# A change to a kernel

A Trainium2 kernel in Tile. Each change is traced through the code before it is run; then its result is given, and at the end why.

## The inputs

From the reference program:

~~~python
D_MODEL = 2048
BATCH = 1
SEQ = 256
DEPTH = 1
BLOCK = 128
N_BRANCH = 4
BRANCH_W = D_MODEL // 4
A_HEADS = 4
A_HD = BRANCH_W // (2 * A_HEADS)
B_WIDTH = BRANCH_W
B_BLOCKS = 8
B_CONV = 4
B_C = 8.0
C_HEADS = 4
C_HD = BRANCH_W // C_HEADS
D_HEADS = 8
D_KV = 2
D_GROUP = D_HEADS // D_KV
D_HD = BRANCH_W // D_HEADS
WINDOW = 128
D_FF = -(-8 * D_MODEL // (3 * 256)) * 256
IN_SIZES = (
    2 * A_HEADS * A_HD, 2 * A_HEADS * A_HD, 2 * A_HEADS * A_HD,
    B_WIDTH, B_WIDTH,
    C_HEADS * C_HD, C_HEADS * C_HD, C_HEADS * C_HD, C_HEADS,
    D_HEADS * D_HD, D_KV * D_HD, D_KV * D_HD,
    N_BRANCH * D_MODEL,
)
IN_COLS = sum(IN_SIZES)
RMS_EPS = 1e-6
NEG_INF = -1e30
kernel_name = 'hybrid_gated_diff_rglru_fox_swa_block'
_drawn_inputs = setup_inputs
def setup_inputs(seed: int = 0) -> dict:
    key = jax.random.key(seed)
    ks = jax.random.split(key, 26)
    f32 = jnp.float32
    def nrm(k, shape, scale):
        return jax.random.normal(k, shape, f32) * scale
    bw = B_WIDTH // B_BLOCKS
    a8 = jax.random.uniform(ks[15], (DEPTH, B_WIDTH), f32, 0.9, 0.999)
    a0 = a8 ** (1.0 / B_C)
    return {
        'x': nrm(ks[0], (BATCH, SEQ, D_MODEL), 1.0),
        'norm_mix': 1.0 + nrm(ks[1], (DEPTH, D_MODEL), 0.02),
        'w_in': nrm(ks[2], (DEPTH, D_MODEL, IN_COLS), D_MODEL ** -0.5),
        'b_gate': nrm(ks[3], (DEPTH, N_BRANCH * D_MODEL), 0.02),
        'diff_lq1': nrm(ks[4], (DEPTH, A_HD), 0.1),
        'diff_lk1': nrm(ks[5], (DEPTH, A_HD), 0.1),
        'diff_lq2': nrm(ks[6], (DEPTH, A_HD), 0.1),
        'diff_lk2': nrm(ks[7], (DEPTH, A_HD), 0.1),
        'diff_subln': 1.0 + nrm(ks[8], (DEPTH, 2 * A_HD), 0.02),
        'lru_conv_w': nrm(ks[9], (DEPTH, B_CONV, B_WIDTH), B_CONV ** -0.5),
        'lru_conv_b': nrm(ks[10], (DEPTH, B_WIDTH), 0.02),
        'lru_wa': nrm(ks[11], (DEPTH, B_BLOCKS, bw, bw), bw ** -0.5),
        'lru_ba': nrm(ks[12], (DEPTH, B_WIDTH), 0.02),
        'lru_wx': nrm(ks[13], (DEPTH, B_BLOCKS, bw, bw), bw ** -0.5),
        'lru_bx': nrm(ks[14], (DEPTH, B_WIDTH), 0.02),
        'lru_lambda': jnp.log(a0) - jnp.log1p(-a0),
        'fox_b_f': 2.0 + nrm(ks[16], (DEPTH, C_HEADS), 0.5),
        'swa_sinks': nrm(ks[17], (DEPTH, D_HEADS), 0.5),
        'w_branch': nrm(ks[18], (DEPTH, N_BRANCH, BRANCH_W, D_MODEL), BRANCH_W ** -0.5),
        'w_out': nrm(ks[19], (DEPTH, D_MODEL, D_MODEL), D_MODEL ** -0.5),
        'norm_ffn': 1.0 + nrm(ks[20], (DEPTH, D_MODEL), 0.02),
        'w_ffn_gate': nrm(ks[21], (DEPTH, D_MODEL, D_FF), D_MODEL ** -0.5),
        'w_ffn_up': nrm(ks[22], (DEPTH, D_MODEL, D_FF), D_MODEL ** -0.5),
        'w_ffn_down': nrm(ks[23], (DEPTH, D_FF, D_MODEL), D_FF ** -0.5),
        'norm_final': 1.0 + nrm(ks[24], (D_MODEL,), 0.02),
    }
def setup_inputs(seed=0):
    import zlib
    import numpy as np
    out = dict(_drawn_inputs(seed))
    spreads = {}
    factors = {'norm_mix': 2.989,
     'b_gate': 8.0,
     'diff_lk1': 4.223,
     'diff_lq2': 4.431,
     'diff_subln': 19.555,
     'lru_ba': 22.145,
     'lru_bx': 46.198,
     'swa_sinks': 44.648,
     'norm_ffn': 4.325,
     'norm_final': 22.847,
     'lru_conv_b': 4.82}
    for name, (base, spread) in spreads.items():
        noise = np.random.default_rng([zlib.crc32(name.encode()), seed]).standard_normal(out[name].shape)
        drawn = base * np.exp(spread * noise) if base else spread * noise
        out[name] = jnp.asarray(drawn.astype(out[name].dtype))
    for name, factor in factors.items():
        out[name] = (out[name] * factor).astype(out[name].dtype)
    return out
~~~

## The kernel

This version passes the check below.

~~~python
from contextlib import ExitStack
import concourse.bass as bass
import concourse.tile as tile
from concourse import mybir
from concourse.masks import make_identity
from concourse._compat import with_exitstack
F32 = mybir.dt.float32
F32R = mybir.dt.float32r
AF = mybir.ActivationFunctionType
ALU = mybir.AluOpType
AX = mybir.AxisListType
P = 128
S = 256
D = 2048
NKT = D // P
DFF = 5632
NFT = DFF // P
NEG = -1.0e30
EPS = 1.0e-6
LAM_INIT = 0.2
C_AQ, C_AK, C_AV, C_BX, C_BG, C_CQ, C_CK, C_CV, C_CF, C_GZ = (
    0, 512, 1024, 1536, 2048, 2560, 3072, 3584, 4096, 4868)
W_CF = 772
@with_exitstack
def hybrid_block_kernel(
    ctx: ExitStack,
    tc: tile.TileContext,
    x, norm_mix, w_in, b_gate, diff_lq1, diff_lk1, diff_lq2, diff_lk2, diff_subln,
    lru_conv_w, lru_conv_b, lru_wa, lru_ba, lru_wx, lru_bx, lru_lambda,
    fox_b_f, swa_sinks, w_branch, w_out, norm_ffn, w_ffn_gate, w_ffn_up, w_ffn_down,
    norm_final, out,
):
    nc = tc.nc
    x = x[0]
    out = out[0]
    w_in = w_in[0]
    w_branch = w_branch[0]
    w_out = w_out[0]
    w_fg = w_ffn_gate[0]
    w_fu = w_ffn_up[0]
    w_fd = w_ffn_down[0]
    const = ctx.enter_context(tc.tile_pool(name="const", bufs=1))
    small = ctx.enter_context(tc.tile_pool(name="small", bufs=2))
    wp = ctx.enter_context(tc.tile_pool(name="wp", bufs=4))
    uv = ctx.enter_context(tc.tile_pool(name="uv", bufs=1))
    psa = ctx.enter_context(tc.tile_pool(name="psa", bufs=2, space=bass.MemoryType.PSUM))
    psb = ctx.enter_context(tc.tile_pool(name="psb", bufs=4, space=bass.MemoryType.PSUM))
    def act(o, i, f=AF.Copy, **kw):
        return nc.scalar.activation(o, i, f, **kw)
    def tt(o, a, b, op, eng=None):
        return (eng or nc.vector).tensor_tensor(out=o, in0=a, in1=b, op=op)
    def ts(o, a, s1, s2, op0, op1=None):
        if op1 is None:
            return nc.vector.tensor_scalar(out=o, in0=a, scalar1=s1, scalar2=None, op0=op0)
        return nc.vector.tensor_scalar(out=o, in0=a, scalar1=s1, scalar2=s2, op0=op0, op1=op1)
    def stt(o, a, s, b, op0, op1, **kw):
        return nc.vector.scalar_tensor_tensor(out=o, in0=a, scalar=s, in1=b, op0=op0, op1=op1, **kw)
    def bank():
        return psb.tile([P, 512], F32, tag="ps", name="ps")
    def rd(t):
        return t.bitcast(F32)
    ident = const.tile([P, P], F32, name="ident")
    pg = const.tile([NKT, P], F32, name="pg")
    nc.scalar.dma_start(pg, norm_mix[0].rearrange("(k p) -> k p", p=P))
    make_identity(nc, ident)
    mhalf = const.tile([P, 8], F32, name="mhalf")
    nc.vector.memset(mhalf, -0.5)
    warm = const.tile([P, 8], F32, name="warm")
    act(warm, mhalf, AF.Square)
    def rsqrt(o, ms, n, scale=None):
        t = ms if scale is None else small.tile([P, n], F32, tag=f"rq_t{n}", name="rq_t")
        y = small.tile([P, n], F32, tag=f"rq_y{n}", name="rq_y")
        z = small.tile([P, n], F32, tag=f"rq_z{n}", name="rq_z")
        if scale is not None:
            ts(t, ms, scale, EPS, ALU.mult, ALU.add)
        tt(y, t, mhalf[:, :n], ALU.pow, nc.gpsimd)
        tt(z, y, y, ALU.mult)
        tt(z, z, t, ALU.mult)
        ts(z, z, -0.5, 1.5, ALU.mult, ALU.add)
        tt(o, y, z, ALU.mult)
    def log1p_series(o, e, n):
        t = small.tile([P, n], F32, tag=f"lp_t{n}", name="lp_t")
        z2 = small.tile([P, n], F32, tag=f"lp_z{n}", name="lp_z2")
        acc = small.tile([P, n], F32, tag=f"lp_a{n}", name="lp_a")
        ts(t, e, 2.0, None, ALU.add)
        nc.vector.reciprocal(t, t)
        tt(t, t, e, ALU.mult)
        tt(z2, t, t, ALU.mult)
        ts(acc, z2, 2.0 / 17.0, 2.0 / 15.0, ALU.mult, ALU.add)
        for k in (13, 11, 9, 7, 5, 3, 1):
            tt(acc, acc, z2, ALU.mult)
            ts(acc, acc, 2.0 / k, None, ALU.add)
        tt(o, acc, t, ALU.mult)
    def wpiece(src, nk, n, pin=False):
        raw = wp.tile([P, nk, n], F32, tag="raw", name="raw", bufs=5)
        nc.sync.dma_start(raw, src.rearrange("(k p) n -> p k n", p=P))
        hi = wp.tile([P, nk, n], F32R, tag="whi", name="whi")
        lo = wp.tile([P, nk, n], F32R, tag="wlo", name="wlo")
        ins = (act(hi, raw), tt(lo, raw, rd(hi), ALU.subtract))
        if pin:
            for i in ins:
                tc.keep_in_program_order(i)
        return hi, lo
    def mm3(acc, xh, xl, kt, t, wh, wl, first, last, pin=False):
        a = xh[:, kt, t * P:(t + 1) * P]
        b = xl[:, kt, t * P:(t + 1) * P]
        for x_, w_, st, sp_ in ((a, wh, first, False), (a, wl, False, False), (b, wh, False, last)):
            m = nc.tensor.matmul(acc, x_, w_, start=st, stop=sp_)
            if pin:
                tc.keep_in_program_order(m)
    later = []
    parity = [0]
    def chunk(w, xh, xl, nkt, at=4, tail=0):
        parity[0] ^= 1
        accs = [psa.tile([P, 512], F32, tag=f"acc{parity[0]}", name="acc") for _ in range(2)]
        rest = []
        for k0 in range(0, nkt, 2):
            if k0 == at:
                while later:
                    later.pop(0)()
            hi, lo = wpiece(w[k0 * P:(k0 + 2) * P, :], 2, 512)
            for j in range(2):
                kt = k0 + j
                for t in range(2):
                    if t and kt >= nkt - tail:
                        rest.append((kt, hi[:, j, :], lo[:, j, :]))
                        continue
                    mm3(accs[t], xh, xl, kt, t, hi[:, j, :], lo[:, j, :], kt == 0, kt == nkt - 1,
                        pin=kt >= nkt - tail)
        for kt, h, lo in rest:
            mm3(accs[1], xh, xl, kt, 1, h, lo, kt == 0, kt == nkt - 1, pin=True)
        return accs
    def trans_bank(nat, c0, nblk):
        pt = bank()
        for i in range(nblk):
            for t in range(2):
                nc.tensor.transpose(pt[:, i * S + t * P:i * S + (t + 1) * P],
                                    nat[:, t, (c0 + i) * P:(c0 + i + 1) * P], ident)
        return pt
    def to_T(nat, th, tl, kt0, nblk=4, c0=0, gcol=None, pin=False):
        for i in range(0, nblk, 2):
            pt = trans_bank(nat, c0 + i, 2)
            if gcol is None:
                h = th[:, kt0 + i:kt0 + i + 2, :].rearrange("p a b -> p (a b)")
                lo = tl[:, kt0 + i:kt0 + i + 2, :].rearrange("p a b -> p (a b)")
                act(h, pt)
                tt(lo, pt, rd(h), ALU.subtract)
            else:
                for j in range(2):
                    g = gcol(i + j)
                    ins = (act(th[:, kt0 + i + j, :], pt[:, j * S:(j + 1) * S], scale=g),
                           stt(tl[:, kt0 + i + j, :], pt[:, j * S:(j + 1) * S], g,
                               rd(th[:, kt0 + i + j, :]), ALU.mult, ALU.subtract))
                    if pin:
                        for m in ins:
                            tc.keep_in_program_order(m)
    y12 = ExitStack()
    yp = y12.enter_context(tc.tile_pool(name="yp", bufs=1))
    gx = ExitStack()
    gp = gx.enter_context(tc.tile_pool(name="gp", bufs=2, side="right"))
    att = ExitStack()
    ap_ = att.enter_context(tc.tile_pool(name="attn", bufs=1, side="right"))
    uth = uv.tile([P, NKT, S], F32R, tag="th", name="uth")
    utl = uv.tile([P, NKT, S], F32R, tag="tl", name="utl")
    zb = const.tile([P, 512], mybir.dt.bfloat16, name="zb")
    nc.vector.memset(zb, 0.0)
    warm_ps = bank()
    def pe_warm(n):
        for _ in range(n):
            tc.keep_in_program_order(nc.tensor.matmul(warm_ps, zb[:, :P], zb, start=True, stop=True))
    pe_warm(6)
    ptg = bank()
    nc.tensor.transpose(ptg[:, :NKT], pg, ident[:NKT, :NKT])
    gmix = const.tile([P, NKT], F32, name="gmix")
    nc.vector.tensor_copy(gmix, ptg[:, :NKT])
    ss = small.tile([P, 2, 4], F32, name="ss")
    xq_tiles = []
    accd = [psa.tile([P, 512], F32, tag=f"acc{1 - i // 2}", name="acc") for i in range(4)]
    n1 = W_CF - 512
    def x_load(kt):
        if kt % 4 == 0:
            xq_tiles.append(gp.tile([P, 2, 512], F32, tag="gate" if kt % 8 else "mixed", name="xq"))
        c0 = kt % 4 * P
        nc.sync.dma_start(xq_tiles[-1][:, :, c0:c0 + S],
                          x[:, kt * P:(kt + 2) * P].rearrange("(t p) n -> p t n", p=P))
    def x_trans(kt):
        pt = trans_bank(xq_tiles[kt // 4], kt % 4, 1)[:, :S]
        g = gmix[:, kt:kt + 1]
        tc.keep_in_program_order(act(uth[:, kt, :], pt, scale=g))
        tc.keep_in_program_order(stt(utl[:, kt, :], pt, g, rd(uth[:, kt, :]), ALU.mult, ALU.subtract))
    x_load(0)
    x_trans(0)
    pe_warm(3)
    for kt in range(NKT):
        hi, lo = wpiece(w_in[kt * P:(kt + 1) * P, C_CF:C_CF + W_CF], 1, W_CF, pin=True)
        if kt == 1:
            x_load(2)
        elif kt % 2 == 0 and 2 <= kt < NKT - 2:
            x_load(kt + 2)
        if kt < NKT - 1:
            x_trans(kt + 1)
        for t in range(2):
            mm3(accd[t][:, :n1], uth, utl, kt, t, hi[:, 0, :n1], lo[:, 0, :n1], kt == 0, kt == NKT - 1)
        for t in range(2):
            mm3(accd[2 + t], uth, utl, kt, t, hi[:, 0, n1:], lo[:, 0, n1:], kt == 0, kt == NKT - 1)
        if kt % 4 in (1, 2):
            junk = ap_.tile([P, 512], F32, tag="junk", name="junk")
            q, t = kt // 4, kt % 4 - 1
            tc.keep_in_program_order(act(junk, xq_tiles[q][:, t, :], AF.Square, accum_out=ss[:, t, q:q + 1]))
    pr = ap_.tile([P, P], F32, name="pr")
    nc.gpsimd.memset(pr, 0.0)
    nc.gpsimd.dma_start(pr[0:16, :], norm_ffn[0].rearrange("(k p) -> k p", p=P))
    nc.gpsimd.dma_start(pr[16:32, :], lru_conv_w[0].rearrange("k (j p) -> (k j) p", p=P))
    nc.gpsimd.dma_start(pr[32:36, :], lru_conv_b[0].rearrange("(j p) -> j p", p=P))
    nc.gpsimd.dma_start(pr[36:40, :], lru_ba[0].rearrange("(j p) -> j p", p=P))
    nc.gpsimd.dma_start(pr[40:44, :], lru_bx[0].rearrange("(j p) -> j p", p=P))
    nc.gpsimd.dma_start(pr[44:48, :], lru_lambda[0].rearrange("(j p) -> j p", p=P))
    nc.gpsimd.dma_start(pr[48:49, :], diff_subln)
    ptp = bank()
    nc.tensor.transpose(ptp[:, :P], pr, ident)
    prm = const.tile([P, 64], F32, name="prm")
    nc.vector.tensor_copy(prm, ptp[:, :64])
    gffn = prm[:, 0:16]
    gsub = small.tile([P, 1], F32, name="gsub", bufs=1)
    ts(gsub, prm[:, 48:49], 1.0 - LAM_INIT, None, ALU.mult)
    wab = ap_.tile([P, 4, P], F32, name="wab")
    wxb = ap_.tile([P, 4, P], F32, name="wxb")
    for wt, src in ((wab, lru_wa), (wxb, lru_wx)):
        nc.gpsimd.memset(wt, 0.0)
        v = src[0].rearrange("(j two) c d -> two c j d", two=2)
        nc.gpsimd.dma_start(wt[0:64, :, 0:64], v[0])
        nc.gpsimd.dma_start(wt[64:128, :, 64:128], v[1])
    sinks = ap_.tile([P, 8], F32, name="sinks")
    nc.gpsimd.dma_start(sinks, swa_sinks[0].partition_broadcast(P))
    foxb = ap_.tile([P, 4], F32, name="foxb")
    nc.gpsimd.dma_start(foxb, fox_b_f[0].partition_broadcast(P))
    dl = ap_.tile([P, 4, 64], F32, name="dl")
    for i, v in enumerate((diff_lq1, diff_lq2, diff_lk1, diff_lk2)):
        nc.gpsimd.dma_start(dl[:, i, :], v[0].partition_broadcast(P))
    nba = ap_.tile([P, S], F32, name="nba")
    nc.gpsimd.iota(nba, pattern=[[1, S]], base=-P, channel_multiplier=-1,
                   allow_small_or_imprecise_dtypes=True)
    nc.gpsimd.affine_select(out=nba, in_=nba, pattern=[[-1, S]], compare_op=ALU.is_ge,
                            fill=NEG, base=P, channel_multiplier=1)
    nbd = ap_.tile([P, S], F32, name="nbd")
    nc.gpsimd.affine_select(out=nbd, in_=nba, pattern=[[1, S]], compare_op=ALU.is_ge,
                            fill=NEG, base=-1, channel_multiplier=-1)
    cmask = ap_.tile([P, S], F32, name="cmask")
    nc.gpsimd.memset(cmask, 0.0)
    nc.gpsimd.affine_select(out=cmask, in_=cmask, pattern=[[-1, S]], compare_op=ALU.is_ge,
                            fill=NEG, base=P, channel_multiplier=1)
    tri = ap_.tile([P, S], F32, name="tri")
    nc.gpsimd.memset(tri, 1.0)
    nc.gpsimd.affine_select(out=tri, in_=tri, pattern=[[1, S]], compare_op=ALU.is_ge,
                            fill=0.0, base=0, channel_multiplier=-1)
    hmask = ap_.tile([P, 2], F32, name="hmask")
    nc.gpsimd.memset(hmask, 1.0)
    nc.gpsimd.affine_select(out=hmask[:, 0:1], in_=hmask[:, 0:1], pattern=[[0, 1]], compare_op=ALU.is_ge,
                            fill=0.0, base=63, channel_multiplier=-1)
    nc.gpsimd.affine_select(out=hmask[:, 1:2], in_=hmask[:, 1:2], pattern=[[0, 1]], compare_op=ALU.is_ge,
                            fill=0.0, base=-64, channel_multiplier=1)
    ms = small.tile([P, 2], F32, name="ms", bufs=1)
    nc.vector.tensor_reduce(out=ms, in_=ss, axis=AX.X, op=ALU.add)
    rstd = const.tile([P, 2], F32, name="rstd")
    rsqrt(rstd, ms, 2, 1.0 / D)
    rstd8 = const.tile([P, 2], F32, name="rstd8")
    ts(rstd8, rstd, 0.125, None, ALU.mult)
    rstdc = const.tile([P, 2], F32, name="rstdc")
    ts(rstdc, rstd, float(P) ** -0.5, None, ALU.mult)
    def evac_nat(accs, r, tag="nat"):
        t4 = ap_.tile([P, 2, 512], F32, tag=tag, name="nat4", bufs=3 if tag == "nat" else None)
        act(t4[:, 0, :], accs[0], scale=r[:, 0:1])
        ts(t4[:, 1, :], accs[1], r[:, 1:2], None, ALU.mult)
        return t4
    def t4tile(name):
        return ap_.tile([P, 4, S], F32, tag="t4", name=name, bufs=6)
    def qT_of(nat, name):
        qT = t4tile(name)
        for i in (0, 2):
            pt = trans_bank(nat, i, 2)
            act(qT[:, i:i + 2, :].rearrange("p a b -> p (a b)"), pt)
        return qT
    def y_out(yn, n, gcol=None):
        yh = yp.tile([P, 4, S], F32R, tag=f"yh{n}", name="yh")
        yl = yp.tile([P, 4, S], F32R, tag=f"yl{n}", name="yl")
        to_T(yn, yh, yl, 0, gcol=gcol)
        return yh, yl
    def softmax_T(pw, nkt):
        pt = bank()
        for i in range(2):
            for kt in range(nkt):
                nc.tensor.transpose(pt[:, (i * nkt + kt) * P:(i * nkt + kt + 1) * P],
                                    pw[:, i, kt * P:(kt + 1) * P], ident)
        wT = ap_.tile([P, 2, 2 * P], F32, tag="wT", name="wT", bufs=2)
        act(wT[:, :, :nkt * P], pt[:, :2 * nkt * P].rearrange("p (a b) -> p a b", a=2))
        return wT
    cfx = ap_.tile([P, 2, 4], F32, name="cfx")
    dqn = ap_.tile([P, 2, 512], F32, tag="nat", name="dqn", bufs=3)
    dkd = ap_.tile([P, 2, 2, 2, 64], F32, name="dkd")
    dvn = ap_.tile([P, 2, P], F32, name="dvn")
    for t in range(2):
        act(dqn[:, t, 0:256], accd[t][:, 4:260], scale=rstd8[:, t:t + 1])
        stt(cfx[:, t, :], accd[t][:, 0:4], rstd[:, t:t + 1], foxb, ALU.mult, ALU.add)
        ts(dqn[:, t, 256:512], accd[2 + t][:, 0:256], rstd8[:, t:t + 1], None, ALU.mult)
        kk = accd[2 + t][:, 256:384].rearrange("p (g d) -> p g d", g=2)
        for d2 in range(2):
            act(dkd[:, t, :, d2, :], kk, scale=rstd[:, t:t + 1])
        ts(dvn[:, t, :], accd[2 + t][:, 384:512], rstd[:, t:t + 1], None, ALU.mult)
    def branch_D():
        qT = qT_of(dqn, "dqT")
        kp = t4tile("dkp").rearrange("p (g h) s -> p g h s", g=2)
        for g in range(2):
            pt = bank()
            for t in range(2):
                nc.tensor.transpose(pt[:, t * P:(t + 1) * P],
                                    dkd[:, t, g].rearrange("p a b -> p (a b)"), ident)
            act(kp[:, g, 0, :], pt[:, :S], scale=hmask[:, 0:1])
            ts(kp[:, g, 1, :], pt[:, :S], hmask[:, 1:2], None, ALU.mult)
        nsink = ap_.tile([P, 8], F32, name="nsink")
        tc.keep_in_program_order(ts(nsink, sinks, -1.0, None, ALU.mult))
        yn = ap_.tile([P, 2, 512], F32, tag="nat", name="ynD", bufs=3)
        for qb in range(2):
            nk = (qb + 1) * P
            nkt = qb + 1
            bias = nbd if qb else nbd[:, P:S]
            py = bank()
            den = small.tile([P, 8], F32, tag="den", name="den")
            for j in range(4):
                g = j // 2
                pl = bank()
                nc.tensor.matmul(pl[:, :2 * nk], qT[:, j, qb * P:(qb + 1) * P], kp[:, g, :, 0:nk],
                                 start=True, stop=True)
                L = ap_.tile([P, 2, S], F32, tag="L", name="L", bufs=4)[:, :, :nk]
                for hf in range(2):
                    stt(L[:, hf, :], bias, 2.0 ** -(2 * j + hf + 1), pl[:, hf * nk:(hf + 1) * nk],
                        ALU.mult, ALU.add)
                nm = small.tile([P, 2], F32, tag="nm", name="nm")
                nc.vector.tensor_reduce(out=nm, in_=L, axis=AX.X, op=ALU.max, negate=True)
                tt(nm, nm, nsink[:, 2 * j:2 * j + 2], ALU.min)
                sd = small.tile([P, 2], F32, tag="sd", name="sd")
                tt(sd, sinks[:, 2 * j:2 * j + 2], nm, ALU.add)
                act(sd, sd, AF.Exp)
                sm = small.tile([P, 2], F32, tag="sm", name="sm")
                for hf in range(2):
                    act(L[:, hf, :], L[:, hf, :], AF.Exp, bias=nm[:, hf:hf + 1], accum_out=sm[:, hf:hf + 1])
                tt(den[:, 2 * j:2 * j + 2], sm, sd, ALU.add)
                wT = softmax_T(L, nkt)
                for hf in range(2):
                    for kt in range(nkt):
                        nc.tensor.matmul(py[:, (2 * j + hf) * 64:(2 * j + hf + 1) * 64],
                                         wT[:, hf, kt * P:(kt + 1) * P], dvn[:, kt, g * 64:(g + 1) * 64],
                                         start=(kt == 0), stop=(kt == nkt - 1))
            nc.vector.reciprocal(den, den)
            tt(yn[:, qb, :].rearrange("p (h d) -> p h d", h=8), py.rearrange("p (h d) -> p h d", h=8),
               den.unsqueeze(2).to_broadcast([P, 8, 64]), ALU.mult)
        return y_out(yn, 3)
    yD = branch_D()
    acc_bx = chunk(w_in[:, C_BX:C_BX + 512], uth, utl, NKT)
    bxn = evac_nat(acc_bx, rstd)
    def to_ch(nat, dst):
        for i in (0, 2):
            pt = trans_bank(nat, i, 2)
            act(dst[:, i:i + 2], pt.rearrange("p (a b) -> p a b", a=2))
    xbp = ap_.tile([P, 4, S + 3], F32, name="xbp")
    nc.gpsimd.memset(xbp[:, :, 0:3], 0.0)
    to_ch(bxn, xbp[:, :, 3:S + 3])
    xc = t4tile("xc")
    for j in range(4):
        ts(xc[:, j, :], xbp[:, j, 0:S], prm[:, 16 + j:17 + j], prm[:, 32 + j:33 + j], ALU.mult, ALU.add)
        for k in range(1, 4):
            stt(xc[:, j, :], xbp[:, j, k:k + S], prm[:, 16 + 4 * k + j:17 + 4 * k + j], xc[:, j, :],
                ALU.mult, ALU.add)
    sp = small.tile([P, 4], F32, name="sp", bufs=1)
    nl = small.tile([P, 4], F32, name="nl", bufs=1)
    lamc = prm[:, 44:48]
    ts(nl, lamc, -1.0, None, ALU.mult)
    tt(sp, nl, lamc, ALU.min)
    act(sp, sp, AF.Exp)
    log1p_series(sp, sp, 4)
    stt(sp, nl, 0.0, sp, ALU.max, ALU.add)
    nsp8 = small.tile([P, 4], F32, name="nsp8", bufs=1)
    ts(nsp8, sp, -8.0, None, ALU.mult)
    ts(sp, sp, 8.0, None, ALU.mult)
    rr = t4tile("rr")
    ii = t4tile("ii")
    for dst, wt, b0 in ((rr, wab, 36), (ii, wxb, 40)):
        for j0 in (0, 2):
            pt = bank()
            for j in (j0, j0 + 1):
                nc.tensor.matmul(pt[:, (j - j0) * S:(j - j0 + 1) * S], wt[:, j, :], xc[:, j, :],
                                 start=True, stop=True)
            for j in (j0, j0 + 1):
                act(dst[:, j, :], pt[:, (j - j0) * S:(j - j0 + 1) * S], AF.Sigmoid,
                    bias=prm[:, b0 + j:b0 + j + 1])
    aa = t4tile("aa")
    for j in range(4):
        act(aa[:, j, :], rr[:, j, :], AF.Exp, scale=nsp8[:, j:j + 1])
        act(rr[:, j, :], rr[:, j, :], AF.Tanh, scale=sp[:, j:j + 1])
    f4 = lambda t: t.rearrange("p a b -> p (a b)")
    tt(f4(ii), f4(ii), f4(xc), ALU.mult, nc.gpsimd)
    q4 = t4tile("q4")
    tt(f4(q4), f4(aa), f4(aa), ALU.mult, nc.gpsimd)
    stt(f4(q4), f4(q4), 1.0, f4(rr), ALU.add, ALU.mult)
    act(f4(q4), f4(q4), AF.Sqrt)
    tt(f4(q4), f4(q4), f4(ii), ALU.mult, nc.gpsimd)
    hh = t4tile("hh")
    for j in range(4):
        nc.vector.tensor_tensor_scan(hh[:, j, :], aa[:, j, :], q4[:, j, :], 0.0, ALU.mult, ALU.add)
    acc_bg = chunk(w_in[:, C_BG:C_BG + 512], uth, utl, NKT)
    bgn = evac_nat(acc_bg, rstd)
    gb = t4tile("gb")
    to_ch(bgn, gb)
    act(f4(gb), f4(gb), AF.Gelu_apprx_tanh)
    tt(f4(gb), f4(gb), f4(hh), ALU.mult, nc.gpsimd)
    yBh = yp.tile([P, 4, S], F32R, tag="yh1", name="yh")
    yBl = yp.tile([P, 4, S], F32R, tag="yl1", name="yl")
    act(f4(yBh), f4(gb))
    tt(f4(yBl), f4(gb), rd(f4(yBh)), ALU.subtract)
    nlf = small.tile([P, 8], F32, name="nlf", bufs=1)
    cx = cfx.rearrange("p a b -> p (a b)")
    cneg = small.tile([P, 8], F32, name="cneg", bufs=1)
    ts(cneg, cx, -1.0, None, ALU.mult)
    tt(nlf, cneg, cx, ALU.min)
    act(nlf, nlf, AF.Exp)
    log1p_series(nlf, nlf, 8)
    stt(nlf, cneg, 0.0, nlf, ALU.max, ALU.add)
    nlb = t4tile("nlb").rearrange("p a (b c) -> p (a b) c", c=P)
    nc.gpsimd.tensor_copy(nlb, nlf.unsqueeze(2).to_broadcast([P, 8, P]))
    pcq = bank()
    nc.tensor.matmul(pcq[:, 0:4], tri[:, 0:P], nlf[:, 0:4], start=True, stop=True)
    nc.tensor.matmul(pcq[:, 4:8], tri[:, P:S], nlf[:, 0:4], start=True, stop=False)
    nc.tensor.matmul(pcq[:, 4:8], tri[:, 0:P], nlf[:, 4:8], start=False, stop=True)
    ncq = small.tile([P, 8], F32, name="ncq", bufs=1)
    nc.vector.tensor_copy(ncq, pcq[:, 0:8])
    acc = chunk(w_in[:, C_CQ:C_CQ + 512], uth, utl, NKT)
    cqT = qT_of(evac_nat(acc, rstdc), "cqT")
    acc = chunk(w_in[:, C_CK:C_CK + 512], uth, utl, NKT)
    ckT = qT_of(evac_nat(acc, rstd), "ckT")
    acc = chunk(w_in[:, C_CV:C_CV + 512], uth, utl, NKT)
    cvn = evac_nat(acc, rstd)
    def branch_C():
        yn = ap_.tile([P, 2, 512], F32, tag="nat", name="ynC", bufs=3)
        for qb in range(2):
            nk = (qb + 1) * P
            nkt = qb + 1
            bias = cmask if qb else cmask[:, P:S]
            py = bank()
            sm = small.tile([P, 4], F32, tag="smc", name="smc")
            for j in range(2):
                L = ap_.tile([P, 2, S], F32, tag="L", name="L", bufs=4)[:, :, :nk]
                pl = bank()
                for hf in range(2):
                    h = 2 * j + hf
                    o = pl[:, hf * S:hf * S + nk]
                    nc.tensor.matmul(o, cqT[:, h, qb * P:(qb + 1) * P], ckT[:, h, 0:nk],
                                     start=True, stop=False)
                    nc.tensor.matmul(o, nlb[:, h, :], tri[:, 0:nk], start=False, stop=(qb == 0))
                    if qb:
                        nc.tensor.matmul(pl[:, hf * S + P:(hf + 1) * S], nlb[:, 4 + h, :], tri[:, 0:P],
                                         start=False, stop=True)
                    stt(L[:, hf, :], o, ncq[:, 4 * qb + h:4 * qb + h + 1], bias, ALU.subtract, ALU.add)
                nm = small.tile([P, 2], F32, tag="nm", name="nm")
                nc.vector.tensor_reduce(out=nm, in_=L, axis=AX.X, op=ALU.max, negate=True)
                for hf in range(2):
                    act(L[:, hf, :], L[:, hf, :], AF.Exp, bias=nm[:, hf:hf + 1],
                        accum_out=sm[:, 2 * j + hf:2 * j + hf + 1])
                wT = softmax_T(L, nkt)
                for hf in range(2):
                    h = 2 * j + hf
                    for kt in range(nkt):
                        nc.tensor.matmul(py[:, h * P:(h + 1) * P], wT[:, hf, kt * P:(kt + 1) * P],
                                         cvn[:, kt, h * P:(h + 1) * P], start=(kt == 0), stop=(kt == nkt - 1))
            nc.vector.reciprocal(sm, sm)
            tt(yn[:, qb, :].rearrange("p (h d) -> p h d", h=4), py.rearrange("p (h d) -> p h d", h=4),
               sm.unsqueeze(2).to_broadcast([P, 4, P]), ALU.mult)
        return y_out(yn, 2)
    yC = branch_C()
    lamt = small.tile([P, 4], F32, name="lamt", bufs=1)
    tt(dl[:, 0:2, :], dl[:, 0:2, :], dl[:, 2:4, :], ALU.mult)
    nc.vector.tensor_reduce(out=lamt[:, 0:2], in_=dl[:, 0:2, :], axis=AX.X, op=ALU.add)
    act(lamt[:, 0:2], lamt[:, 0:2], AF.Exp)
    tt(lamt[:, 2:3], lamt[:, 1:2], lamt[:, 0:1], ALU.subtract)
    ts(lamt[:, 2:3], lamt[:, 2:3], LAM_INIT, None, ALU.subtract)
    acc = chunk(w_in[:, C_AQ:C_AQ + 512], uth, utl, NKT)
    aqT = qT_of(evac_nat(acc, rstd8), "aqT")
    acc = chunk(w_in[:, C_AK:C_AK + 512], uth, utl, NKT)
    akn = evac_nat(acc, rstd)
    akp = [t4tile("akp").rearrange("p (a b) c -> p a b c", a=2) for _ in range(2)]
    for i in (0, 2):
        pt = trans_bank(akn, i, 2)
        pv = pt.rearrange("p (a b) -> p a b", a=2)
        act(akp[i // 2][:, :, 0, :], pv, scale=hmask[:, 0:1])
        ts(akp[i // 2][:, :, 1, :], pv, hmask[:, 1:2], None, ALU.mult)
    acc = chunk(w_in[:, C_AV:C_AV + 512], uth, utl, NKT)
    avn = evac_nat(acc, rstd)
    def branch_A():
        yn = ap_.tile([P, 2, 512], F32, tag="nat", name="ynA", bufs=3)
        for qb in range(2):
            nk = (qb + 1) * P
            nkt = qb + 1
            bias = nba if qb else nba[:, P:S]
            py = bank()
            sm = small.tile([P, 4, 2], F32, tag="sma", name="sma")
            rc = small.tile([P, 4], F32, tag="rca", name="rca")
            for j in range(2):
                W = ap_.tile([P, 2, S], F32, tag="L", name="W", bufs=4)[:, :, :nk]
                for hf in range(2):
                    h = 2 * j + hf
                    pl = bank()
                    nc.tensor.matmul(pl[:, :2 * nk], aqT[:, h, qb * P:(qb + 1) * P], akp[j][:, hf, :, 0:nk],
                                     start=True, stop=True)
                    L = ap_.tile([P, 2, S], F32, tag="L", name="L", bufs=4)[:, :, :nk]
                    stt(L, bias.unsqueeze(1).to_broadcast([P, 2, nk]), 2.0 ** -(2 * (h + 1)),
                        pl[:, :2 * nk].rearrange("p (a b) -> p a b", a=2), ALU.mult, ALU.add)
                    nm = small.tile([P, 2], F32, tag="nm", name="nm")
                    nc.vector.tensor_reduce(out=nm, in_=L, axis=AX.X, op=ALU.max, negate=True)
                    for m in range(2):
                        act(L[:, m, :], L[:, m, :], AF.Exp, bias=nm[:, m:m + 1], accum_out=sm[:, h, m:m + 1])
                    nc.vector.reciprocal(rc[:, h:h + 1], sm[:, h, 1:2])
                    stt(rc[:, h:h + 1], sm[:, h, 0:1], lamt[:, 2:3], rc[:, h:h + 1], ALU.mult, ALU.mult)
                    stt(W[:, hf, :], L[:, 1, :], rc[:, h:h + 1], L[:, 0, :], ALU.mult, ALU.add)
                wT = softmax_T(W, nkt)
                for hf in range(2):
                    h = 2 * j + hf
                    for kt in range(nkt):
                        nc.tensor.matmul(py[:, h * P:(h + 1) * P], wT[:, hf, kt * P:(kt + 1) * P],
                                         avn[:, kt, h * P:(h + 1) * P], start=(kt == 0), stop=(kt == nkt - 1))
            r0 = small.tile([P, 4], F32, tag="r0a", name="r0a")
            nc.vector.reciprocal(r0, sm[:, :, 0])
            y4 = yn[:, qb, :].rearrange("p (h d) -> p h d", h=4)
            tt(y4, py.rearrange("p (h d) -> p h d", h=4), r0.unsqueeze(2).to_broadcast([P, 4, P]), ALU.mult)
            sq = ap_.tile([P, 512], F32, tag="junk", name="sqa")
            tt(sq, yn[:, qb, :], yn[:, qb, :], ALU.mult, nc.gpsimd)
            m4 = small.tile([P, 4], F32, tag="m4", name="m4")
            nc.vector.tensor_reduce(out=m4, in_=sq.rearrange("p (h d) -> p h d", h=4), axis=AX.X, op=ALU.add)
            rsqrt(r0, m4, 4, 1.0 / P)
            tt(y4, y4, r0.unsqueeze(2).to_broadcast([P, 4, P]), ALU.mult)
        return y_out(yn, 0, gcol=lambda i: gsub)
    yA = branch_A()
    att.close()
    mx = ExitStack()
    mxp = mx.enter_context(tc.tile_pool(name="mxp", bufs=1, side="right"))
    mth = mxp.tile([P, NKT, S], F32R, name="mth")
    mtl = mxp.tile([P, NKT, S], F32R, name="mtl")
    ys = {0: yA, 1: (yBh, yBl), 2: yC, 3: yD}
    units = [(0, 1), (0, 3), (0, 2), (1, 1), (1, 3), (0, 0), (1, 2), (1, 0)]
    units += [(c, n) for c in (2, 3) for n in (1, 3, 2, 0)]
    mixed_of = {}
    for c, n in units:
        if n == 1:
            mixed_of[c] = gp.tile([P, 2, 512], F32, tag="mixed", name="mixed")
        mixed = mixed_of[c]
        col = n * D + c * 512
        bb = gp.tile([P, 512], F32, tag="bb", name="bb")
        nc.gpsimd.dma_start(bb, b_gate[0, col:col + 512].partition_broadcast(P))
        ag = chunk(w_in[:, C_GZ + col:C_GZ + col + 512], uth, utl, NKT)
        gate = gp.tile([P, 2, 512], F32, tag="gate", name="gate")
        for t in range(2):
            stt(gate[:, t, :], ag[t], rstd[:, t:t + 1], bb, ALU.mult, ALU.add)
        act(gate, gate, AF.Sigmoid)
        pp = chunk(w_branch[n, :, c * 512:(c + 1) * 512], ys[n][0], ys[n][1], 4)
        for t in range(2):
            if n == 1:
                tt(mixed[:, t, :], gate[:, t, :], pp[t], ALU.mult)
            else:
                tt(gate[:, t, :], gate[:, t, :], pp[t], ALU.mult)
                tt(mixed[:, t, :], mixed[:, t, :], gate[:, t, :], ALU.add, nc.gpsimd)
        if n == 0:
            later.append(lambda m=mixed, c=c: to_T(m, mth, mtl, 4 * c))
    y12.close()
    hp = ctx.enter_context(tc.tile_pool(name="hp", bufs=1))
    hn = hp.tile([P, 2, D], F32, name="hn")
    fp = ctx.enter_context(tc.tile_pool(name="fp", bufs=2))
    vth = uv.tile([P, NKT, S], F32R, tag="th", name="vth")
    vtl = uv.tile([P, NKT, S], F32R, tag="tl", name="vtl")
    ss2 = small.tile([P, 2, 4], F32, name="ss2", bufs=1)
    def sumsq(dst, src):
        junk = fp.tile([P, 512], F32, tag="junk", name="junk2", bufs=1)
        act(junk, src, AF.Square, accum_out=dst)
    for c in range(4):
        cs = slice(c * 512, (c + 1) * 512)
        nc.sync.dma_start(hn[:, :, cs], x[:, cs].rearrange("(t p) n -> p t n", p=P))
        acc = chunk(w_out[:, cs], mth, mtl, NKT)
        for t in range(2):
            tt(hn[:, t, cs], hn[:, t, cs], acc[t], ALU.add)
        later.append(lambda c=c, cs=cs: to_T(hn[:, :, cs], vth, vtl, 4 * c,
                                             gcol=lambda i: gffn[:, 4 * c + i:4 * c + i + 1]))
        for t in range(2):
            sumsq(ss2[:, t, c:c + 1], hn[:, t, cs])
    mx.close()
    gx.close()
    rstd2 = const.tile([P, 2], F32, name="rstd2")
    ms2 = small.tile([P, 2], F32, name="ms2", bufs=1)
    nc.vector.tensor_reduce(out=ms2, in_=ss2, axis=AX.X, op=ALU.add)
    rsqrt(rstd2, ms2, 2, 1.0 / D)
    hid = ctx.enter_context(tc.tile_pool(name="hid", bufs=1))
    hth = hid.tile([P, NFT, S], F32R, name="hth")
    htl = hid.tile([P, NFT, S], F32R, name="htl")
    for f in range(DFF // 512):
        fs = slice(f * 512, (f + 1) * 512)
        ag = chunk(w_fg[:, fs], vth, vtl, NKT)
        hd = fp.tile([P, 2, 512], F32, tag="hd", name="hd")
        for t in range(2):
            act(hd[:, t, :], ag[t], AF.Silu, scale=rstd2[:, t:t + 1])
        au = chunk(w_fu[:, fs], vth, vtl, NKT)
        for t in range(2):
            stt(hd[:, t, :], au[t], rstd2[:, t:t + 1], hd[:, t, :], ALU.mult, ALU.mult)
        later.append(lambda hd=hd, f=f: to_T(hd, hth, htl, 4 * f))
    gfin = uv.tile([P, D], F32, tag="th", name="gfin")
    nc.gpsimd.dma_start(gfin, norm_final.partition_broadcast(P))
    ss3 = small.tile([P, 2, 4], F32, name="ss3", bufs=1)
    pre3 = small.tile([P, 2], F32, name="pre3", bufs=1)
    for c in range(4):
        cs = slice(c * 512, (c + 1) * 512)
        acc = chunk(w_fd[:, cs], hth, htl, NFT, tail=8 if c == 3 else 0)
        for t in range(2):
            tt(hn[:, t, cs], hn[:, t, cs], acc[t], ALU.add)
            sumsq(ss3[:, t, c:c + 1], hn[:, t, cs])
            if c < 3:
                tt(hn[:, t, cs], hn[:, t, cs], gfin[:, cs], ALU.mult, nc.gpsimd)
                continue
            ms3, r, z, r3 = (small.tile([P, 1], F32, tag=f"r3{i}", name="r3") for i in range(4))
            stt(ms3, ss3[:, t, 3:4], 1.0 / D, pre3[:, t:t + 1], ALU.mult, ALU.add)
            tt(r, ms3, mhalf[:, 0:1], ALU.pow, nc.gpsimd)
            tc.keep_in_program_order(tt(hn[:, t, cs], hn[:, t, cs], gfin[:, cs], ALU.mult))
            stt(z, ms3, r, r, ALU.mult, ALU.mult)
            ts(z, z, -0.5, 1.5, ALU.mult, ALU.add)
            tt(r3, r, z, ALU.mult)
            for i in range(4):
                o = hn[:, t, i * 512:(i + 1) * 512]
                if i % 2:
                    act(o, o, scale=r3)
                else:
                    ts(o, o, r, z, ALU.mult, ALU.mult)
                nc.sync.dma_start(out[t * P:(t + 1) * P, i * 512:(i + 1) * 512], o)
        if c == 2:
            nc.vector.tensor_reduce(out=pre3, in_=ss3[:, :, 0:3], axis=AX.X, op=ALU.add)
            ts(pre3, pre3, 1.0 / D, EPS, ALU.mult, ALU.add)
_INS = ['x', 'norm_mix', 'w_in', 'b_gate', 'diff_lq1', 'diff_lk1', 'diff_lq2', 'diff_lk2', 'diff_subln',
        'lru_conv_w', 'lru_conv_b', 'lru_wa', 'lru_ba', 'lru_wx', 'lru_bx', 'lru_lambda',
        'fox_b_f', 'swa_sinks', 'w_branch', 'w_out', 'norm_ffn', 'w_ffn_gate', 'w_ffn_up', 'w_ffn_down',
        'norm_final']
_OUTS = [((1, 256, 2048), 'float32')]
def kernel(**inputs):
    import numpy as _np
    import concourse.bacc as _bacc
    import concourse.tile as _tile
    from concourse import mybir as _mybir
    from concourse.bass_utils import run_bass_kernel_spmd as _run
    nc = _bacc.Bacc("TRN2", target_bir_lowering=False, num_devices=1)
    arrays, args = {}, []
    for name in _INS:
        a = _np.ascontiguousarray(inputs[name])
        arrays[f"in_{name}_dram"] = a
        args.append(nc.dram_tensor(f"in_{name}_dram", a.shape, _mybir.dt.from_np(a.dtype), kind="ExternalInput").ap())
    for i, (shape, dtype) in enumerate(_OUTS):
        dt = _mybir.dt.from_np(_np.dtype(dtype))
        args.append(nc.dram_tensor(f"out_{i}_dram", shape, dt, kind="ExternalOutput").ap())
    with _tile.TileContext(nc, schedule_with_timeline_sim=True) as tc:
        hybrid_block_kernel(tc, *args)
    r = _run(nc, [arrays], core_ids=[0])
    got = tuple(r.results[0][f"out_{i}_dram"] for i in range(len(_OUTS)))
    return got[0]
~~~

## The check

Each version is built for the chip and then run in the instruction-level simulator with its race detector on. The run must end, and the outputs must be finite and agree with the reference within bounds. A version can fail by a data race, a semaphore race, a deadlock, NaN or inf, wrong values, a read of memory that it has not written, or a refusal by the build. The simulator fills memory that was never written with NaN and refuses most reads of bytes that still belong to an earlier tile. Tile gives a tile its slot at its first write; tiles of one tag take their slots in the order in which the code first writes them, while other ready work may be reordered; a deadlock over slots is found when the kernel is built.

## Change 1, to the kernel above

~~~diff
--- before.py
+++ after.py
@@ -612,7 +612,7 @@
     pre3 = small.tile([P, 2], F32, name="pre3", bufs=1)
     for c in range(4):
         cs = slice(c * 512, (c + 1) * 512)
-        acc = chunk(w_fd[:, cs], hth, htl, NFT, tail=8 if c == 3 else 0)
+        acc = chunk(w_fd[:, cs], hth, htl, NFT, tail=10 if c == 3 else 0)
         for t in range(2):
             tt(hn[:, t, cs], hn[:, t, cs], acc[t], ALU.add)
             sumsq(ss3[:, t, c:c + 1], hn[:, t, cs])
~~~

### Trace

1. The diff has one hunk, in the last loop: `tail=8 if c == 3 else 0` becomes `tail=10 if c == 3 else 0`. It changes only the `chunk(w_fd[:, cs], hth, htl, NFT, ...)` call for c = 3. The touched objects are the list `rest`, the `whi` and `wlo` slots of pool `wp`, the `pin` flags, and the order of matmuls into `accs[0]` and `accs[1]`. No shape or index into DRAM changes.

2. Range of the tail. NFT = 5632 // 128 = 44, so `kt >= nkt - tail` was kt >= 36 and becomes kt >= 34. The loop `for k0 in range(0, nkt, 2)` makes 22 pieces. Deferred pieces were k0 = 36, 38, 40, 42, four in all. They become k0 = 34, 36, 38, 40, 42, five in all. Since 34 is even, no piece is split between the immediate and deferred parts.

3. Are all products still accumulated once? For kt = 0..33 both t = 0 and t = 1 issue at once. For kt = 34..43, t = 0 issues at once and `rest.append((kt, hi[:, j, :], lo[:, j, :]))` stores t = 1, ten entries. The last loop runs `mm3(accs[1], xh, xl, kt, 1, h, lo, kt == 0, kt == nkt - 1, pin=True)` over those ten. `start` on `accs[1]` comes at kt = 0 and `stop` at kt = 43, each once. The arithmetic closes: the same 44 × 3 products per accumulator.

4. PSUM. The two accumulators are separate `psa` tiles, each [P, 512] in fp32, 2048 bytes, one bank. The Trainium skill's PSUM page says a `first_mm` clears bits over its own bank and quadrants; separate banks keep the interleaved groups apart. This closes.

5. How long does each weight tile live? `wp` is opened with `bufs=4`. In `wpiece`, `hi = wp.tile([P, nk, n], F32R, tag="whi", name="whi")` and the `wlo` line give no `bufs`, so each tag has 4 slots. `raw` has `bufs=5`, but its readers are only `act(hi, raw)` and the subtract, so it is freed as soon as hi and lo are written; it is not held by `rest`. The hi and lo tiles of a deferred piece are held until their t = 1 matmuls in the last loop.

6. Slots by hand, before the change. Pieces 36, 38, 40, 42 occupy the 4 slots of `whi`. Piece 42 takes the slot of piece 34, whose matmuls for both t are in the ordinary part. All four can be resident when `rest` begins. Four held, four slots: it fits exactly.

7. Slots by hand, after the change. Piece 34 (index 17) takes one slot, and 36, 38 and 40 the other three. Piece 42 (index 21) is the fifth and needs another `whi` slot. Tiles of a tag are first written in code order, so piece 42 comes after piece 40, and a slot opens only when one of pieces 34..40 has all its readers done. The first to be free would be piece 34, after the `rest` matmuls of kt = 34 and 35. `wlo` has the same count.

8. Could the scheduler move those `rest` matmuls ahead of the piece 42 matmuls? They write `accs[1]`, and they have no data dependence on `accs[0]`, so free reordering might rescue it. The code forbids that: t = 0 matmuls carry `pin=kt >= nkt - tail`, true for kt = 34..43, and the `rest` matmuls carry `pin=True`; both reach `tc.keep_in_program_order(m)`. Pinned in program order, t = 0 matmuls of kt = 42 and 43 precede the t = 1 matmul of kt = 34.

9. The cycle follows. `act(hi, raw)` for piece 42 waits for a `whi` slot. That slot waits for the pinned `accs[1]` matmuls of kt = 34 and 35. Those wait behind the pinned `accs[0]` matmuls of kt = 42 and 43. Those read piece 42's hi and lo, which wait for the slot. No other holder of the tag can free one: pieces 36, 38 and 40 are deferred still later, and earlier pieces are already replaced.

10. Remaining places. `later` was emptied at k0 = 4 of c = 0's chunk, so nothing else intervenes in c = 3. The tail evacuations of `acc[0]` and `acc[1]` are unchanged. SBUF space is unchanged, since the slot counts did not move.

11. Weighing. One fault was found, certain on every schedule that honours the pins: five pieces to be held in four `whi`/`wlo` slots, with the only releasing readers ordered after the fifth piece's users. Slot deadlocks are found while the kernel is built, before any value is computed. The forecast is a deadlock.

Verdict before the run: it deadlocks (chance of passing: 3 in 100).

### Result

The version deadlocked.

~~~text
DeadlockException: Deadlock detected!
Tile whi_11435 (needed by I-11437, InstActivation from kernel.py::49) is waiting for a slot of tag 'whi' (without tag= or offset=, a tile's tag is its name) of pool 'wp' (bufs=4); all of that tag's slots are held by whi_11387, whi_11399, whi_11411, whi_11423.
If the tiles on a line above must be live at the same time, raise bufs= for their tag or give some of them another tag.
  line 659, in kernel: with _tile.TileContext(nc, schedule_with_timeline_sim=True) as tc:
~~~

## Trying a fix

Steps 7 to 9 found this fault: `whi_11435` is piece 42, whose `act(hi, raw)` waits, and `whi_11387`, `whi_11399`, `whi_11411`, `whi_11423` are pieces 34 to 40, filling `bufs=4`. Five `whi` and five `wlo` slots are needed; two `raw` slots pay for them.

~~~diff
--- before.py
+++ after.py
@@ -42,5 +42,5 @@
     const = ctx.enter_context(tc.tile_pool(name="const", bufs=1))
     small = ctx.enter_context(tc.tile_pool(name="small", bufs=2))
-    wp = ctx.enter_context(tc.tile_pool(name="wp", bufs=4))
+    wp = ctx.enter_context(tc.tile_pool(name="wp", bufs=5))
     uv = ctx.enter_context(tc.tile_pool(name="uv", bufs=1))
     psa = ctx.enter_context(tc.tile_pool(name="psa", bufs=2, space=bass.MemoryType.PSUM))
@@ -93,5 +93,5 @@
         tt(o, acc, t, ALU.mult)
     def wpiece(src, nk, n, pin=False):
-        raw = wp.tile([P, nk, n], F32, tag="raw", name="raw", bufs=5)
+        raw = wp.tile([P, nk, n], F32, tag="raw", name="raw", bufs=3)
         nc.sync.dma_start(raw, src.rearrange("(k p) n -> p k n", p=P))
         hi = wp.tile([P, nk, n], F32R, tag="whi", name="whi")
~~~

Five slots hold pieces 34 to 42, and piece 42 reuses piece 32's slot, whose readers precede the deferred ones. At 4096 bytes a slot, `wp` stays at 13 slots, 53248 bytes per partition; without the cut the attention phase, near 212224 bytes by hand, would likely overflow 208 KiB. Three `raw` slots delay loads, but their two readers free them without waiting on deferred matmuls. A changed schedule is the small remaining risk. Chance of passing: 92 in 100.

The patched version passed the check.

The run confirms that five `whi` and five `wlo` slots hold the widened tail; it was not run on a chip. The patch cures the fault for the check and keeps `tail=10`. It gives up two `raw` slots of load-ahead. No run tested `bufs=5` for `wp` without that cut, so the need for it rests on the hand total, and "delay loads" was not timed. Another place is the tail count: four slots carry at most `tail=8`.

## Why change 1 failed

The check states that a tile gets its slot at its first write and that tiles of one tag are first written in code order. A slot held by an earlier tile opens only when all uses of that tile are done. Before the change `tail=8` deferred pieces 36 to 42, four tiles per tag in four slots, so the last deferred piece had a slot before any deferred matmul had to run. With `tail=10` the fifth piece, piece 42, needs a slot that only matmuls pinned behind its own `accs[0]` matmuls can free.

On a chip. The build stops while the instructions are being ordered, so no program exists and nothing reaches a chip.

The trace in hindsight. The deciding steps are 7 to 9, and they hold. Step 8 rests on `tc.keep_in_program_order`, whose definition is not printed. The result agrees with step 8's reading of the pins and shows that no reordering rescued the fifth piece. The patched version passed with the pins and the ten deferred entries in place, which fits a shortage of exactly one slot per tag.

To carry over. When a change widens a deferred tail, count the pieces whose tiles stay in use until the deferred matmuls, and compare with the `bufs` of their tag, checking whether pinned program order puts the releasing reads after the next piece's use.
